# A change to a kernel

A Trainium2 kernel in raw Bass. Each change is traced through the code before it is run; then its result is given, and at the end why.

## The inputs

From the reference program:

~~~python
D_MODEL = 1024
BATCH = 1
SEQ = 512
DEPTH = 1
DEC_BATCH = 1
DEC_SEQ = 512
PAST_LEN = 128
GRID_W = 64
POOL_WINDOWS = (2, 4, 8, 16)
POOL_GROUP = 128
POOL_WIDTH = POOL_GROUP * len(POOL_WINDOWS)
N_HEADS = 8
N_KV_HEADS = 2
HEAD_DIM = 64
Q_WIDTH = N_HEADS * HEAD_DIM
KV_WIDTH = N_KV_HEADS * HEAD_DIM
ROPE_THETA = 10000.0
Q_BLOCK = 128
IN_WIDTH = POOL_WIDTH + Q_WIDTH + 2 * KV_WIDTH + 2 * D_MODEL
N_KEYS = 128
N_EXPERTS = N_KEYS * N_KEYS
PEER_HEADS = 8
PEER_QDIM = 256
PEER_HALF = PEER_QDIM // 2
PEER_TOPK = 16
TOKEN_CHUNK = 128
EPS = 1e-6
kernel_name = "hybrid_pool_gqa_peer_encoder"
_drawn_inputs = setup_inputs
def setup_inputs(seed: int = 0) -> dict:
    key = jax.random.key(seed)
    ks = jax.random.split(key, 17)
    f32 = jnp.float32
    nrm = lambda k, shape: jax.random.normal(k, shape, f32)
    return {
        "x_prompt": nrm(ks[0], (BATCH, SEQ, D_MODEL)),
        "x_sample": nrm(ks[1], (DEC_BATCH, DEC_SEQ, D_MODEL)),
        "g_mix": 1.0 + 0.05 * nrm(ks[2], (DEPTH, D_MODEL)),
        "w_in": nrm(ks[3], (DEPTH, D_MODEL, IN_WIDTH)) * D_MODEL ** -0.5,
        "pool_w": nrm(ks[4], (DEPTH, len(POOL_WINDOWS), POOL_GROUP, POOL_GROUP)) * POOL_GROUP ** -0.5,
        "pool_scale": 1.0 + 0.1 * nrm(ks[5], (DEPTH, POOL_WIDTH)),
        "q_norm": 1.0 + 0.05 * nrm(ks[6], (DEPTH, HEAD_DIM)),
        "k_norm": 1.0 + 0.05 * nrm(ks[7], (DEPTH, HEAD_DIM)),
        "w_pool_out": nrm(ks[8], (DEPTH, POOL_WIDTH, D_MODEL)) * POOL_WIDTH ** -0.5,
        "w_attn_out": nrm(ks[9], (DEPTH, Q_WIDTH, D_MODEL)) * Q_WIDTH ** -0.5,
        "w_out": nrm(ks[10], (DEPTH, D_MODEL, D_MODEL)) * D_MODEL ** -0.5,
        "g_ffn": 1.0 + 0.05 * nrm(ks[11], (DEPTH, D_MODEL)),
        "w_query": nrm(ks[12], (DEPTH, D_MODEL, PEER_HEADS * PEER_QDIM)) * D_MODEL ** -0.5,
        "sub_keys": nrm(ks[13], (DEPTH, PEER_HEADS, 2, N_KEYS, PEER_HALF)) * PEER_HALF ** -0.5,
        "expert_u": nrm(ks[14], (DEPTH, N_EXPERTS, D_MODEL)) * D_MODEL ** -0.5,
        "expert_v": nrm(ks[15], (DEPTH, N_EXPERTS, D_MODEL)) * 0.25,
        "g_final": 1.0 + 0.05 * nrm(ks[16], (D_MODEL,)),
    }
def setup_inputs(seed=0):
    import zlib
    import numpy as np
    out = dict(_drawn_inputs(seed))
    spreads = {}
    factors = {'q_norm': 8.0, 'k_norm': 8.0}
    for name, (base, spread) in spreads.items():
        noise = np.random.default_rng([zlib.crc32(name.encode()), seed]).standard_normal(out[name].shape)
        drawn = base * np.exp(spread * noise) if base else spread * noise
        out[name] = __import__('jax').numpy.asarray(drawn.astype(out[name].dtype))
    for name, factor in factors.items():
        out[name] = (out[name] * factor).astype(out[name].dtype)
    return out
~~~

## The kernel

This version passes the check below. Parts that the changes do not touch are left out, as marked.

~~~python
from contextlib import ExitStack
import concourse.bass as bass
from concourse import mybir
ALU = mybir.AluOpType
ACT = mybir.ActivationFunctionType
AX = mybir.AxisListType
F32 = mybir.dt.float32
U32 = mybir.dt.uint32
P = 128
BATCHES = 2
T = 512
D = 1024
TT = T // P
KD = D // P
WINDOWS = (2, 4, 8, 16)
GROUPS = len(WINDOWS)
HEADS, KV_HEADS, HD = 8, 2, 64
PAIRS = HEADS // KV_HEADS
POOL_W, Q_W, KV_W = GROUPS * P, HEADS * HD, KV_HEADS * HD
# ... lines 20 to 23 left out
PEER_HEADS, N_KEYS, TOPK = 8, 128, 16
HALVES = 2 * PEER_HEADS
EPS = 1e-6
CHUNK = 256
LOWEST = -3.0e38
CAND_RUNS = []
CAND = 0
# ... lines 31 to 37 left out
EDGE = 8
BAND_W = 3 * P + 2 * EDGE
BANKS = 6
WSLOTS = 4
RING = 8
BODY = 2 * RING
# ... lines 44 to 50 stand in the diff
    for k in range(KD):
        yield (b, "hT", k), None
    for c in range(2):
# ... lines 54 to 86 left out
    for k in range(KD):
        yield (b, "h2T", k), None
    for c in range(HALVES // 2):
        for hp in (2 * c, 2 * c + 1):
# ... lines 91 to 96 stand in the diff
        JOB[_job] = len(JOB)
        if _chunk is not None:
            if _chunk not in LAST_JOB:
                CHUNKS.append(_chunk)
            LAST_JOB[_chunk] = _job
# ... lines 102 to 108 stand in the diff
    with ctx:
        def sb(name, shape, dt=F32):
            return ctx.enter_context(nc.sbuf_tensor(name, shape, dt))
        def sem(name):
            return ctx.enter_context(nc.semaphore(name))
        def sems(name, n):
            return [sem(f"{name}{i}") for i in range(n)]
        banks = [ctx.enter_context(nc.psum_tensor(f"bank{i}", [P, 512], F32)) for i in range(BANKS)]
        o_banks = [ctx.enter_context(nc.psum_tensor(f"o_bank{i}", [P, PAIRS, P], F32)) for i in range(2)]
        wslot = sb("wslot", [P, WSLOTS, KD * CHUNK])
        keys_sb = sb("keys_sb", [P, WSLOTS, 2 * N_KEYS])
        region_a = sb("region_a", [P, TT * D])
        region_b = sb("region_b", [P, TT * D])
# ... lines 122 to 136 stand in the diff
        qk_norm_sb = sb("qk_norm_sb", [P, 2, HD])
        g_row = sb("g_row", [P, D])
        idx = sb("idx", [P, BATCHES, TT * SLOTS], U32)
        idx_now = sb("idx_now", [P, 2, RING], U32)
        gate = sb("gate", [P, BATCHES, TT, SLOTS])
        dots = sb("dots", [P, TT * SLOTS])
        dots_now = sb("dots_now", [P, BODY])
        stat = sb("stat", [P, 3, TT])
# ... lines 145 to 148 left out
        xa = region_b[:, :].rearrange("p (t d) -> p t d", t=TT)
        hT = region_a[:, :].rearrange("p (k t) -> p k t", k=KD)
        gate_pool = region_b[:, :].rearrange("p (k t) -> p k t", k=KD)
# ... lines 152 to 165 stand in the diff
        probsT = region_s[:, 3 * T:5 * T].rearrange("p (a s) -> p a s", a=2)
        peer_q = region_s[:, 0:2 * T].rearrange("p (a t) -> p a t", a=2)
        score = region_s[:, 2 * T:6 * T].rearrange("p (a t n) -> p a t n", a=4, t=TT)
# ... lines 169 to 173 left out
        best_at = scratch(TT * HALVES * TOPK // 2).bitcast(mybir.dt.uint16).rearrange(
            "p (t a k) -> p t a k", t=TT, a=HALVES)
        sel_f = scratch(HALVES * TOPK).rearrange("p (a k) -> p a k", a=HALVES)
# ... lines 177 to 182 stand in the diff
        keys_loaded = sems("keys_loaded", WSLOTS)
        x_loaded = sems("x_loaded", TT)
        res_loaded = sem("res_loaded")
        first_loaded, consts_loaded = sem("first_loaded"), sem("consts_loaded")
        g_loaded = sem("g_loaded")
        act_step, dve_step = sem("act_step"), sem("dve_step")
        std_ready = sem("std_ready")
        xr_ready = sem("xr_ready")
        head_sq_ready, head_std_ready, roped = sem("head_sq_ready"), sem("head_std_ready"), sem("roped")
        pool_merged = sem("pool_merged")
        max_ready, exp_ready, probs_ready = sem("max_ready"), sem("exp_ready"), sem("probs_ready")
        merged_ready, x1_ready = sem("merged_ready"), sem("x1_ready")
        std2_ready, h2_ready = sem("std2_ready"), sem("h2_ready")
        halves_done = sem("halves_done")
        top_ready, top_exp = sem("top_ready"), sem("top_exp")
        idx_ready = sem("idx_ready")
        row_landed = sems("row_landed", RING)
# ... lines 200 to 205 stand in the diff
            eng.wait_ge(bank_filled[n % BANKS], n // BANKS + 1)
            return banks[n % BANKS]
        def moved(eng, *job):
            n = JOB[job]
            eng.wait_ge(bank_freed[n % BANKS], n // BANKS + 1)
        def frees(*job):
            return bank_freed[JOB[job] % BANKS]
        block = ctx.enter_context(nc.Block())
        @block.sync
        def _(sp):
# ... lines 216 to 229 left out
            for b in range(BATCHES):
                if b:
                    load_x(b)
                for n, chunk in enumerate(chunk_order(b)):
# ... lines 234 to 253 left out
                    else:
                        w = w_out if name == "out" else w_query
                        src = w[:, c * CHUNK:(c + 1) * CHUNK].rearrange("(k p) n -> p k n", p=P)
                        dst = dst.rearrange("p (k n) -> p k n", k=KD)
                    sp.dma_start(dst, src).then_inc(w_loaded[m % WSLOTS], 16)
                    if name == "query":
                        sp.dma_start(keys_sb[:, m % WSLOTS, :],
                                     keysT[:, c * 2 * N_KEYS:(c + 1) * 2 * N_KEYS]).then_inc(
                                         keys_loaded[m % WSLOTS], 16)
                    if b == 0 and n == 3:
                        sp.dma_start(rope[:], rope_c).then_inc(consts_loaded, 16)
                        sp.dma_start(qk_norm_sb[:, 0, :], q_norm.partition_broadcast(P)).then_inc(consts_loaded, 16)
                        sp.dma_start(qk_norm_sb[:, 1, :], k_norm.partition_broadcast(P)).then_inc(consts_loaded, 16)
                        sp.dma_start(band[:], band_c).then_inc(consts_loaded, 16)
                        sp.dma_start(pool_w_sb[:], pool_w.rearrange("g c d -> c g d")).then_inc(consts_loaded, 16)
                        sp.dma_start(pool_scale_sb[:], pool_scale).then_inc(consts_loaded, 16)
                        sp.dma_start(iota[:], iota_c).then_inc(consts_loaded, 16)
                        sp.dma_start(g_row[:], g_ffn.partition_broadcast(P)).then_inc(g_loaded, 16)
                    if name == "out" and c == 1:
# ... lines 273 to 278 stand in the diff
            count = 0
            for n in range(m % WSLOTS, m + 1, WSLOTS):
                count += 2 if CHUNKS[n][1] == "attn_out" else 1
            eng.wait_ge(w_loaded[m % WSLOTS], 16 * count)
            return m % WSLOTS
        @block.tensor
        def _(pe):
            def fill(*job):
                n = JOB[job]
                if n >= BANKS:
                    pe.wait_ge(bank_freed[n % BANKS], n // BANKS)
                return banks[n % BANKS]
            def done(ins, *job):
                ins.then_inc(bank_filled[JOB[job] % BANKS], 1)
            def turned(job, src):
                bank = fill(*job)
                for t in range(TT):
                    ins = nc.tensor.transpose(bank[:, t * P:(t + 1) * P], src(t), ident[:])
                done(ins, *job)
            def token_major(job, chunk, lhs, tp):
                slot = chunk_landed(pe, chunk)
                w = wslot[:, slot, :].rearrange("p (k n) -> p k n", k=KD)
                bank = fill(*job)
# ... lines 302 to 317 left out
            for b in range(BATCHES):
# ... lines 319 to 412 left out
                pe.wait_ge(merged_ready, KD * (b + 1))
                for c in range(D // CHUNK):
                    for tp in range(2):
# ... lines 416 to 422 stand in the diff
                    for hp in (2 * c, 2 * c + 1):
                        feature_major((b, "query", hp), (b, "query", c), h2T, hp % 2 * P, KD)
# ... lines 425 to 427 left out
                    for hp in (2 * c, 2 * c + 1):
                        moved(pe, b, "query", hp)
                        bank = fill(b, "keys", hp)
                        for t in range(TT):
                            ins = nc.tensor.matmul(bank[:, t * P:(t + 1) * P],
                                                   peer_q[:, hp % 2, t * P:(t + 1) * P],
# ... lines 434 to 439 stand in the diff
            def link(ins):
                n_act[0] += 1
                ins.then_inc(act_step, 1)
                act.wait_ge(act_step, n_act[0])
            def move(dst, job, func=ACT.Identity, scale=1.0, view=None):
                bank = filled(act, *job)
                src = bank[:] if view is None else view(bank)
                nc.scalar.activation(dst, src, func, scale=scale).then_inc(frees(*job), 1)
            def norm1(b):
                if b:
                    act.wait_ge(idx_ready, TT * b)
                for t in range(TT):
                    act.wait_ge(x_loaded[t], 16 * (b + 1))
                    link(nc.scalar.activation(junk, xa[:, t, :], ACT.Square, accum_out=stat[:, 0, t:t + 1]))
                nc.scalar.activation(stat[:, 0, :], stat[:, 0, :], ACT.Sqrt, bias=eps[:],
                                     scale=1.0 / D).then_inc(std_ready, 1)
            def projections(b):
# ... lines 457 to 460 left out
                pair = lambda bank: bank[:].rearrange("p (t n) -> p t n", t=2)
# ... lines 462 to 509 left out
            def norm2(b):
                for t in range(TT):
                    act.wait_ge(x1_ready, b * 8 + 8)
                    link(nc.scalar.activation(junk, x1s[b][:, t, :], ACT.Square, accum_out=stat[:, 1, t:t + 1]))
                nc.scalar.activation(stat[:, 1, :], stat[:, 1, :], ACT.Sqrt, bias=eps[:],
                                     scale=1.0 / D).then_inc(std2_ready, 1)
            def queries(b):
                for k in range(KD):
                    move(h2T[:, k, :], (b, "h2T", k))
                for c in range(HALVES // 2):
                    for hp in (2 * c, 2 * c + 1):
                        move(peer_q[:, hp % 2, :], (b, "query", hp))
                    for hp in (2 * c, 2 * c + 1):
                        if hp >= 4:
                            act.wait_ge(halves_done, b * HALVES + hp - 3)
                        move(score[:, hp % 4, :, :], (b, "keys", hp),
                             view=lambda bank: bank[:].rearrange("p (t n) -> p t n", t=TT))
            def gate_exp(b, t):
                act.wait_ge(top_ready, b * TT + t + 1)
# ... lines 529 to 539 stand in the diff
                act.dma_start(ys[b][0, t * P:(t + 1) * P, :], x1s[b][:, t, :]).then_inc(y_stored, 16)
            act.wait_ge(dve_step, 1)
            norm1(0)
# ... lines 543 to 546 left out
            queries(0)
            for t in range(TT):
                gate_exp(0, t)
# ... lines 550 to 564 stand in the diff
        @block.gpsimd
# ... lines 566 to 573 stand in the diff
                                n0 = i * BODY + base + t * SLOTS + half * RING
                                pool.wait_ge(rows_used, n0 + 1)
                                pool.sem_inc(slot_ok, 1)
                                nc.gpsimd.tensor_copy(
                                    idx_now[:, half, :],
                                    idx[:, b, bass.ds(i * BODY + t * SLOTS + half * RING, RING)]).then_inc(idx_staged, 1)
                                pool.wait_ge(idx_staged, (i * 2 + half + 1) + (base + t * SLOTS) // RING)
                                for r in range(RING):
                                    pool.wait_ge(rows_used, n0 + r + 1)
                                    pool.sem_inc(slot_ok, 1)
                                    nc.gpsimd.indirect_dma_start(
                                        ring[:, r, :], None, table,
                                        bass.IndirectOffsetOnAxis(ap=idx_now[:, half, r:r + 1], axis=0)).then_inc(row_landed[r], 16)
        @block.vector
        def _(dve):
            n_dve = [0]
            def step(ins):
                n_dve[0] += 1
                ins.then_inc(dve_step, 1)
            def sync():
                dve.wait_ge(dve_step, n_dve[0])
            def link(ins):
                step(ins)
                sync()
            def norm1(b):
                dve.wait_ge(std_ready, b + 1)
                link(nc.vector.reciprocal(stat[:, 0, :], stat[:, 0, :]))
                for t in range(TT):
                    nc.vector.tensor_scalar(xa[:, t, :], xa[:, t, :], stat[:, 0, t:t + 1], None,
                                            ALU.mult).then_inc(xr_ready, 1)
# ... lines 604 to 641 left out
            def pool_out(b):
                for d in range(KD):
                    bank = filled(dve, b, "pool_out", d)
                    nc.vector.tensor_tensor(merged[:, d, :], gate_pool[:, d, :], bank[:],
                                            ALU.mult).then_inc(frees(b, "pool_out", d), 1)
# ... lines 647 to 660 left out
            def attention(b, first, last):
                if first == 0:
                    row_max(b, 0)
                for i in range(first, last):
                    if i + 1 < n_att:
                        row_max(b, i + 1)
                    normalise(b, i)
            def attn_out(b, first, last):
                for d in range(first, last):
                    moved(dve, b, "gate_attn", d)
                    bank = filled(dve, b, "attn_out", d)
                    g = gate_attn[:, d % 2, :]
                    nc.vector.tensor_tensor(g, g, bank[:], ALU.mult).then_inc(frees(b, "attn_out", d), 1)
                    moved(dve, b, "attn_out", d)
                    nc.vector.tensor_tensor(merged[:, d, :], merged[:, d, :], g, ALU.add).then_inc(merged_ready, 1)
            def out(b):
                dve.wait_ge(res_loaded, 16 * (b + 1))
                for c in range(D // CHUNK):
                    for tp in range(2):
                        bank = filled(dve, b, "out", c, tp)
                        x = x1s[b][:, 2 * tp:2 * tp + 2, c * CHUNK:(c + 1) * CHUNK]
                        ins = nc.vector.tensor_tensor(x, x, bank[:].rearrange("p (t n) -> p t n", t=2), ALU.add)
                        ins.then_inc(frees(b, "out", c, tp), 1)
                for c in range(D // CHUNK):
                    for tp in range(2):
                        moved(dve, b, "out", c, tp)
                dve.sem_inc(x1_ready, 8)
            def norm2(b):
                if b == 0:
                    dve.wait_ge(g_loaded, 16)
# ... lines 691 to 698 stand in the diff
                for t in range(TT):
                    step(nc.vector.max(best[:, t, hp, 0:8], s[:, t, :]))
# ... lines 701 to 710 left out
                for t in range(TT):
                    ins = nc.vector.max_index(best_at[:, t, hp, 8:16], best[:, t, hp, 8:16], s[:, t, :])
                ins.then_inc(halves_done, 1)
            def candidates(out, first, second):
                for a, rows, cols, off in CAND_RUNS:
                    dst = out[:, :, off:off + rows * cols]
# ... lines 717 to 726 left out
            def merge(b, t):
# ... lines 728 to 756 left out
                found = sel_f[:, PEER_HEADS:, :]
                link(nc.vector.tensor_copy(pos, pos_i))
# ... lines 759 to 765 stand in the diff
                nc.vector.tensor_copy(idx[:, b, t * SLOTS:(t + 1) * SLOTS].rearrange("p (h k) -> p h k", k=TOPK),
                                      found).then_inc(idx_ready, 1)
                link(nc.vector.tensor_copy(cand[:, :, 0:1], top[:, :, 0:1]))
                nc.vector.tensor_tensor(top, top, cand[:, :, 0:1].to_broadcast([P, PEER_HEADS, TOPK]),
                                        ALU.subtract).then_inc(top_ready, 1)
                dve.wait_ge(top_exp, b * TT + t + 1)
# ... lines 772 to 803 stand in the diff
                link(nc.vector.reciprocal(stat[:, 2, t:t + 1], stat[:, 2, t:t + 1]))
                nc.vector.scalar_tensor_tensor(out=x1s[b][:, t, :], in0=x1s[b][:, t, :], scalar=stat[:, 2, t:t + 1],
                                               in1=g_row[:], op0=ALU.mult, op1=ALU.mult).then_inc(y_ready, 1)
            step(nc.vector.memset(eps[:], EPS))
            dve.sem_inc(rows_used, RING)
# ... lines 809 to 813 left out
            out(0)
            norm2(0)
# ... lines 816 to 844 stand in the diff
    s, t = np.arange(T)[:, None], np.arange(T)[None, :]
    for g, w in enumerate(WINDOWS):
        lo, hi = np.clip(t - w // 2, 0, T), np.clip(t + w - w // 2, 0, T)
        m = ((s >= lo) & (s < hi)) / (hi - lo).astype(np.float32) - (s == t)
        for kind, tile in enumerate((0, 1, TT - 1)):
# ... lines 850 to 856 left out
    for axis, pos in enumerate((tok // GRID_W, tok % GRID_W)):
        ang = pos.astype(np.float32)[:, :, None] * inv.astype(np.float32)
# ... lines 859 to 865 stand in the diff
    import numpy as np
    import concourse.bacc as bacc
# ... lines 868 to 870 left out
    arrays = {
        "x_prompt": a["x_prompt"], "x_sample": a["x_sample"], "w_in": a["w_in"][0], "pool_w": a["pool_w"][0],
        "w_pool_out": a["w_pool_out"][0], "w_attn_out": a["w_attn_out"][0], "w_out": a["w_out"][0],
# ... lines 874 to 879 stand in the diff
    }
    nc = bacc.Bacc("TRN2", target_bir_lowering=False, num_devices=1)
# ... lines 882 to 891 left out
~~~

## The check

Each version is built for the chip and then run in the instruction-level simulator with its race detector on. The run must end, and the outputs must be finite and agree with the reference within bounds. A version can fail by a data race, a semaphore race, a deadlock, NaN or inf, wrong values, a read of memory that it has not written, or a refusal by the build. The simulator fills memory that was never written with NaN and refuses most reads of bytes that still belong to an earlier tile.

## Change 1, to the kernel above

~~~diff
--- before.py
+++ after.py
@@ -44,7 +44,19 @@
 SUB = 2 * BODY
 SLOTS = PEER_HEADS * TOPK
 SUBS = SLOTS // SUB
-PHASE = TT * SLOTS
+GATHERED = (TT, 1)
+DENSE = TT - GATHERED[1]
+DENSE_T = DENSE * P
+PHASE_START = {(0, 0): 0, (0, 1): GATHERED[0] * SLOTS, (1, 0): 2 * GATHERED[0] * SLOTS,
+               (1, 1): (2 * GATHERED[0] + GATHERED[1]) * SLOTS}
+BLOCK = 32
+BLOCKS = DENSE_T // BLOCK
+OH_RING = 8
+COLS_BESIDE = {(0, 1): 6, (1, 0): 4, (1, 1): 4}
+COLS_START = {(0, 1): 0}
+COLS_START[(1, 0)] = COLS_START[(0, 1)] + GATHERED[0] * SUBS * COLS_BESIDE[(0, 1)]
+COLS_START[(1, 1)] = COLS_START[(1, 0)] + GATHERED[1] * SUBS * COLS_BESIDE[(1, 0)]
+assert COLS_START[(1, 1)] + GATHERED[1] * SUBS * COLS_BESIDE[(1, 1)] == N_KEYS
 def attention_steps():
     return [(t, j, half) for t in range(TT) for j in range(PAIRS) for half in range(KV_HEADS)]
 def jobs_of(b):
@@ -91,6 +103,8 @@
             yield (b, "query", hp), (b, "query", c)
         for hp in (2 * c, 2 * c + 1):
             yield (b, "keys", hp), (b, "query", c)
+    for t in range(GATHERED[b], TT):
+        yield (b, "chosen", t), None
 JOB, CHUNKS, LAST_JOB = {}, [], {}
 for _b in range(BATCHES):
     for _job, _chunk in jobs_of(_b):
@@ -102,7 +116,7 @@
 def chunk_order(b):
     return [c for c in CHUNKS if c[0] == b]
 def encoder_kernel(nc, x_prompt, x_sample, w_in, pool_w, w_pool_out, w_attn_out, w_out, w_query,
-                   keysT, expert_u, expert_v, g_mix, pool_scale, q_norm, k_norm, g_ffn, g_final,
+                   keysT, expert_u, expert_v, expert_uT, g_mix, pool_scale, q_norm, k_norm, g_ffn, g_final,
                    ident_c, band_c, rope_c, iota_c, y_prompt, y_sample):
     xs, ys = (x_prompt, x_sample), (y_prompt, y_sample)
     ctx = ExitStack()
@@ -122,15 +136,14 @@
         region_c = sb("region_c", [P, TT * D])
         h2 = sb("h2", [P, TT, D])
         ring = sb("ring", [P, RING, D])
-        region_p = sb("region_p", [P, TT * POOL_W])
-        region_m = sb("region_m", [P, GROUPS * T])
+        region_p = sb("region_p", [P, TT * POOL_W + GROUPS * T])
         region_q = sb("region_q", [P, TT * QKV_W + 2 * QK_HEADS * HD])
         region_s = sb("region_s", [P, 6 * T])
         gate_attn = sb("gate_attn", [P, 2, T])
         ident = sb("ident", [P, P])
         band = sb("band", [P, GROUPS, BAND_W])
         rope = sb("rope", [P, TT, 2, HD])
-        iota = sb("iota", [P, CAND])
+        iota = sb("iota", [P, P])
         pool_w_sb = sb("pool_w_sb", [P, GROUPS, P])
         g_mix_sb = sb("g_mix_sb", [P, KD])
         pool_scale_sb = sb("pool_scale_sb", [P, GROUPS])
@@ -152,14 +165,16 @@
         merged = gate_pool
         h2T = gate_pool
         x1s = [r[:, :].rearrange("p (t d) -> p t d", t=TT) for r in (region_c, region_a)]
-        pool_in = region_p[:, :].rearrange("p (t c) -> p t c", t=TT)
-        attnT = region_p[:, :].rearrange("p (j t) -> p j t", j=PAIRS)
-        pooledT = region_m[:, :].rearrange("p (g t) -> p g t", g=GROUPS)
-        qT = region_m[:, :].rearrange("p (j t) -> p j t", j=PAIRS)
+        region_p0, region_p1 = region_p[:, 0:TT * POOL_W], region_p[:, TT * POOL_W:]
+        pool_in = region_p0.rearrange("p (t c) -> p t c", t=TT)
+        attnT = region_p0.rearrange("p (j t) -> p j t", j=PAIRS)
+        pooledT = region_p1.rearrange("p (g t) -> p g t", g=GROUPS)
+        qT = region_p1.rearrange("p (j t) -> p j t", j=PAIRS)
         qkv = region_q[:, 0:TT * QKV_W].rearrange("p (t n) -> p t n", t=TT)
         rope1 = region_q[:, TT * QKV_W:TT * QKV_W + QK_HEADS * HD]
         rope2 = region_q[:, TT * QKV_W + QK_HEADS * HD:]
-        junk = region_q[:, 0:D]
+        junk, last_junk = region_q[:, 0:D], region_p[:, 0:D]
+        h2_to_turn = [h2, region_q[:, 0:TT * D].rearrange("p (t d) -> p t d", t=TT)]
         mixedT = region_s[:, 0:GROUPS * T].rearrange("p (g t) -> p g t", g=GROUPS)
         kT = region_s[:, 0:T]
         probs = region_s[:, T:3 * T].rearrange("p (a s) -> p a s", a=2)
@@ -177,6 +192,21 @@
         cand = scratch(PEER_HEADS * CAND).rearrange("p (h n) -> p h n", h=PEER_HEADS)
         cand_id = scratch(PEER_HEADS * CAND).rearrange("p (h n) -> p h n", h=PEER_HEADS)
         match = scratch(TOPK * CAND)
+        chosen = region_s[:, 0:3 * DENSE_T].rearrange("p (a t) -> p a t", a=3)
+        parts = region_s[:, 3 * DENSE_T:5 * DENSE_T].rearrange("p (t a n) -> p t a n", t=DENSE, a=2)
+        part_u = region_s[:, 5 * DENSE_T:5 * DENSE_T + SLOTS].bitcast(U32)
+        one_hot_i = keys_sb[:, :, :].rearrange("p a (b n) -> p (a b) n", n=P)
+        one_hot_j = gate_attn[:, :, :].rearrange("p a (b n) -> p (a b) n", n=P)
+        blocks = [region_q[:, 0:N_KEYS * BLOCK], region_p[:, 0:N_KEYS * BLOCK]]
+        weight_dram = nc.dram_tensor("expert_weights", (P, BLOCKS, N_KEYS, BLOCK), F32, kind="Internal").ap()
+        u_cols = [wslot[:, n, 0:D].rearrange("p (k i) -> p k i", k=KD) for n in range(2)]
+        v_cols = [wslot[:, 2 + n, 0:D] for n in range(2)]
+        UNIT = 3 * DENSE_T
+        weights_in = [region_s[:, n * UNIT:(n + 1) * UNIT] for n in range(2)]
+        hidden = [region_q[:, n * DENSE_T:(n + 1) * DENSE_T] for n in range(2)]
+        dense_out = banks
+        dense_in = [o[:, :, :].rearrange("p a b -> p (a b)")
+                    for o in o_banks]
         bank_filled, bank_freed = sems("bank_filled", BANKS), sems("bank_freed", BANKS)
         o_filled, o_freed = sems("o_filled", 2), sems("o_freed", 2)
         w_loaded = sems("w_loaded", WSLOTS)
@@ -200,6 +230,13 @@
         rows_used = sem("rows_used")
         idx_staged, slot_ok = sem("idx_staged"), sem("slot_ok")
         dots_saved, gelu_ready = sem("dots_saved"), sem("gelu_ready")
+        parts_ready, one_hot_ready = sem("parts_ready"), sem("one_hot_ready")
+        block_filled, block_freed = sems("block_filled", 2), sems("block_freed", 2)
+        block_moved, block_stored = sem("block_moved"), sems("block_stored", 2)
+        u_loaded, v_loaded, weights_loaded = sems("u_loaded", 2), sems("v_loaded", 2), sems("weights_loaded", 2)
+        col_filled, col_moved = sem("col_filled"), sem("col_moved")
+        hidden_ready, col_added = sem("hidden_ready"), sem("col_added")
+        dense_added = sem("dense_added")
         std3_ready, y_ready, y_stored = sem("std3_ready"), sem("y_ready"), sem("y_stored")
         def filled(eng, *job):
             n = JOB[job]
@@ -273,6 +310,47 @@
                         load_residual(b)
             sp.wait_ge(h2_ready, BATCHES * TT)
             sp.dma_start(g_row[:], g_final.partition_broadcast(P)).then_inc(g_loaded, 16)
+            for n in range(BLOCKS):
+                sp.wait_ge(block_moved, 8 * (n + 1))
+                sp.dma_start(weight_dram[:, n, :, :].rearrange("i j t -> i (j t)"),
+                             blocks[n % 2]).then_inc(block_stored[n % 2], 16)
+            for n in range(2):
+                sp.wait_ge(block_stored[n], 16 * BLOCKS // 2)
+            def load_column(j, q, waits):
+                if waits:
+                    sp.wait_ge(col_filled, j - 1)
+                sp.dma_start(u_cols[q].rearrange("p k i -> p (k i)").unsqueeze(1),
+                             expert_uT[:, bass.ds(j, 1), :]).then_inc(u_loaded[q], 16)
+                if waits:
+                    sp.wait_ge(col_added, j + 1)
+                sp.dma_start(v_cols[q].unsqueeze(1),
+                             expert_v.rearrange("(i j) d -> i j d", j=N_KEYS)[:, bass.ds(j, 1), :]).then_inc(
+                                 v_loaded[q], 16)
+            def load_weights(j, cols, u, waits):
+                if waits:
+                    sp.wait_ge(hidden_ready, j - cols)
+                sp.dma_start(weights_in[u][:, 0:cols * DENSE_T].rearrange("p (b j t) -> p b j t", j=cols, t=BLOCK),
+                             weight_dram[:, :, bass.ds(j, cols), :]).then_inc(weights_loaded[u], 16)
+            first = True
+            for key in COLS_BESIDE:
+                cols = COLS_BESIDE[key] // 2
+                count = GATHERED[key[0]] * SUBS
+                j0 = COLS_START[key]
+                def both(base, waits, waits_w):
+                    for u in range(2):
+                        load_weights(base + u * cols, cols, u, waits_w)
+                        for c in range(cols):
+                            q = (u * cols + c) % 2
+                            load_column(base + u * cols + c, q, waits or u * cols + c >= 2)
+                if first:
+                    both(j0, False, False)
+                    with sp.Fori(1, count) as i:
+                        both(i * (2 * cols) + j0, True, True)
+                else:
+                    sp.wait_ge(hidden_ready, j0)
+                    with sp.Fori(0, count) as i:
+                        both(i * (2 * cols) + j0, True, True)
+                first = False
         FIRST_ALL, CONSTS_ALL = 2 * 16, 7 * 16
         def chunk_landed(eng, chunk):
             m = CHUNKS.index(chunk)
@@ -416,7 +494,7 @@
                         token_major((b, "out", c, tp), (b, "out", c), merged, tp)
                 pe.wait_ge(h2_ready, TT * (b + 1))
                 for k in range(KD):
-                    turned((b, "h2T", k), lambda t: h2[:, t, k * P:(k + 1) * P])
+                    turned((b, "h2T", k), lambda t: h2_to_turn[b][:, t, k * P:(k + 1) * P])
                 for k in range(KD):
                     moved(pe, b, "h2T", k)
                 for c in range(HALVES // 2):
@@ -434,6 +512,57 @@
                                                    keys_sb[:, m % WSLOTS, hp % 2 * N_KEYS:(hp % 2 + 1) * N_KEYS],
                                                    start=True, stop=True)
                         done(ins, b, "keys", hp)
+            b = 1
+            for t in range(GATHERED[b], TT):
+                pe.wait_ge(parts_ready, t - GATHERED[b] + 1)
+                bank = fill(b, "chosen", t)
+                for a, src in enumerate((parts[:, t - GATHERED[b], 0, :], parts[:, t - GATHERED[b], 1, :],
+                                         gate[:, b, t, :])):
+                    ins = nc.tensor.transpose(bank[:, a * P:(a + 1) * P], src, ident[:])
+                done(ins, b, "chosen", t)
+            for n in range(2):
+                pe.sem_inc(block_filled[n], 1)
+            pe.sem_inc(col_added, 2)
+            with pe.Fori(0, DENSE_T // OH_RING) as i:
+                for r in range(OH_RING):
+                    pe.wait_ge(one_hot_ready, i * OH_RING + r + 1)
+                    if r % 4 == 0:
+                        pe.wait_ge(block_freed[r // 4], i + 1)
+                    ins = nc.tensor.matmul(dense_in[r // 4][:, r % 4 * P:(r % 4 + 1) * P], one_hot_i[:, r, :],
+                                           one_hot_j[:, r, :], start=True, stop=True)
+                    if r % 4 == 3:
+                        ins.then_inc(block_filled[r // 4], 1)
+            def take_column(j, q, turn):
+                pe.wait_ge(u_loaded[q], turn * 16)
+                if isinstance(j, int) and j < 2:
+                    for n in range(2):
+                        pe.wait_ge(block_freed[n], DENSE_T // OH_RING + 1)
+                else:
+                    pe.wait_ge(col_moved, j - 1)
+                for k in range(KD):
+                    ins = nc.tensor.matmul(dense_in[q][:, 0:DENSE_T], u_cols[q][:, k, :],
+                                           h2T[:, k, T - DENSE_T:T], start=(k == 0), stop=(k == KD - 1))
+                ins.then_inc(col_filled, 1)
+            def add_column(j, q, turn, start=False, stop=False):
+                pe.wait_ge(v_loaded[q], turn * 16)
+                pe.wait_ge(hidden_ready, j + 1)
+                for t in range(DENSE):
+                    for n in range(2):
+                        ins = nc.tensor.matmul(dense_out[2 * t + n][:], hidden[q][:, t * P:(t + 1) * P],
+                                               v_cols[q][:, n * 512:(n + 1) * 512], start=start, stop=stop,
+                                               skip_group_check=True)
+                ins.then_inc(col_added, 1)
+            take_column(0, 0, 1)
+            take_column(1, 1, 1)
+            for t in range(GATHERED[b], TT):
+                moved(pe, b, "chosen", t)
+            add_column(0, 0, 1, start=True)
+            with pe.Fori(0, (N_KEYS - 2) // 2) as i:
+                take_column(i * 2 + 2, 0, i + 2)
+                add_column(i * 2 + 1, 1, i + 1)
+                take_column(i * 2 + 3, 1, i + 2)
+                add_column(i * 2 + 2, 0, i + 2)
+            add_column(N_KEYS - 1, 1, N_KEYS // 2, stop=True)
         @block.scalar
         def _(act):
             n_act = [0]
@@ -529,11 +658,43 @@
                 g = gate[:, b, t, :]
                 nc.scalar.activation(g, g, ACT.Exp).then_inc(top_exp, 1)
             def gelu(b):
-                act.wait_ge(dots_saved, (b + 1) * PHASE // BODY)
-                nc.scalar.activation(dots[:], dots[:], ACT.Gelu).then_inc(gelu_ready, 1)
+                act.wait_ge(dots_saved, sum(GATHERED[:b + 1]) * SLOTS // BODY)
+                d = dots[:, 0:GATHERED[b] * SLOTS]
+                nc.scalar.activation(d, d, ACT.Gelu).then_inc(gelu_ready, 1)
+            def store_weights():
+                for t in range(GATHERED[1], TT):
+                    c = chosen[:, :, (t - GATHERED[1]) * P:(t - GATHERED[1] + 1) * P]
+                    move(c, (1, "chosen", t), view=lambda bank: bank[:, 0:3 * P].rearrange("p (a t) -> p a t", a=3))
+                for n in range(2):
+                    act.sem_inc(block_freed[n], 1)
+                def pair(turn, stored):
+                    for n in range(2):
+                        if stored is not None:
+                            act.wait_ge(block_stored[n], stored)
+                        dst = blocks[n].rearrange("p (j t) -> p t j", t=BLOCK)
+                        for q in range(BLOCK // 4):
+                            act.wait_ge(block_filled[q % 2], turn + (n * BLOCK // 8 + q // 2 + 2))
+                            nc.scalar.activation(dst[:, 4 * q:4 * q + 4, :],
+                                                 dense_in[q % 2].rearrange("p (t j) -> p t j", t=4),
+                                                 ACT.Identity).then_inc(block_freed[q % 2], 1)
+                            act.wait_ge(block_freed[q % 2], turn + (n * BLOCK // 8 + q // 2 + 2))
+                            act.sem_inc(block_moved, 1)
+                pair(0, None)
+                with act.Fori(1, BLOCKS // 2) as i:
+                    pair(i * (2 * BLOCK // 8), i * 16)
+            def hidden_columns(first, count):
+                with act.Fori(0, count // 2) as i:
+                    for q in range(2):
+                        j = i * 2 + (first + q)
+                        act.wait_ge(col_filled, j + 1)
+                        act.wait_ge(col_added, j + 1)
+                        nc.scalar.activation(hidden[q], dense_in[q][:, 0:DENSE_T], ACT.Gelu).then_inc(col_moved, 1)
             def finish(b, t):
-                act.wait_ge(rows_used, RING + (2 * b + 1) * PHASE + (t + 1) * SLOTS)
-                link(nc.scalar.activation(junk, x1s[b][:, t, :], ACT.Square, accum_out=stat[:, 2, t:t + 1]))
+                if t < GATHERED[b]:
+                    act.wait_ge(rows_used, RING + PHASE_START[b, 1] + (t + 1) * SLOTS)
+                else:
+                    act.wait_ge(dense_added, t - GATHERED[b] + 1)
+                link(nc.scalar.activation(last_junk, x1s[b][:, t, :], ACT.Square, accum_out=stat[:, 2, t:t + 1]))
                 nc.scalar.activation(stat[:, 2, t:t + 1], stat[:, 2, t:t + 1], ACT.Sqrt, bias=eps[:],
                                      scale=1.0 / D).then_inc(std3_ready, 1)
                 act.wait_ge(y_ready, b * TT + t + 1)
@@ -550,15 +711,21 @@
             norm1(1)
             projections(1)
             attention(1)
-            gelu(0)
             gates(1)
             norm2(1)
             queries(1)
             for t in range(TT):
                 gate_exp(1, t)
+            store_weights()
+            gelu(0)
+            for n in range(2):
+                act.wait_ge(block_stored[n], 16 * BLOCKS // 2)
+            hidden_columns(0, COLS_START[1, 0])
             for t in range(TT):
                 finish(0, t)
+            hidden_columns(COLS_START[1, 0], COLS_START[1, 1] - COLS_START[1, 0])
             gelu(1)
+            hidden_columns(COLS_START[1, 1], N_KEYS - COLS_START[1, 1])
             for t in range(TT):
                 finish(1, t)
             act.wait_ge(y_stored, 16 * BATCHES * TT)
@@ -566,8 +733,8 @@
         def _(pool):
             for b in range(BATCHES):
                 for phase, table in enumerate((expert_u, expert_v)):
-                    base = (2 * b + phase) * PHASE
-                    for t in range(TT):
+                    base = PHASE_START[b, phase]
+                    for t in range(GATHERED[b]):
                         pool.wait_ge(idx_ready, b * TT + t + 1)
                         with pool.Fori(0, SLOTS // BODY) as i:
                             for half in range(2):
@@ -691,8 +858,13 @@
                 dve.wait_ge(std2_ready, b + 1)
                 link(nc.vector.reciprocal(stat[:, 1, :], stat[:, 1, :]))
                 for t in range(TT):
-                    nc.vector.scalar_tensor_tensor(out=h2[:, t, :], in0=x1s[b][:, t, :], scalar=stat[:, 1, t:t + 1],
-                                                   in1=g_row[:], op0=ALU.mult, op1=ALU.mult).then_inc(h2_ready, 1)
+                    nc.vector.scalar_tensor_tensor(out=h2_to_turn[b][:, t, :], in0=x1s[b][:, t, :],
+                                                   scalar=stat[:, 1, t:t + 1], in1=g_row[:], op0=ALU.mult,
+                                                   op1=ALU.mult).then_inc(h2_ready, 1)
+                if b:
+                    dve.wait_ge(h2_ready, TT * (b + 1))
+                    for t in range(GATHERED[b]):
+                        link(nc.vector.tensor_copy(h2[:, t, :], h2_to_turn[b][:, t, :]))
             def top_halves(b, hp):
                 moved(dve, b, "keys", hp)
                 s = score[:, hp % 4]
@@ -759,7 +931,7 @@
                 for h in range(PEER_HEADS):
                     hit = match.rearrange("p (k n) -> p k n", n=CAND)
                     link(nc.vector.tensor_tensor(hit, pos[:, h, :].unsqueeze(2).to_broadcast([P, TOPK, CAND]),
-                                                 iota[:].unsqueeze(1).to_broadcast([P, TOPK, CAND]), ALU.is_equal))
+                                                 iota[:, 0:CAND].unsqueeze(1).to_broadcast([P, TOPK, CAND]), ALU.is_equal))
                     link(nc.vector.tensor_tensor(hit, hit, cand_id[:, h:h + 1, :].to_broadcast([P, TOPK, CAND]),
                                                  ALU.mult))
                     link(nc.vector.tensor_reduce(found[:, h, :], hit, AX.X, ALU.add))
@@ -772,32 +944,83 @@
                 link(nc.vector.tensor_reduce(cand[:, :, 0], top, AX.X, ALU.add))
                 link(nc.vector.reciprocal(cand[:, :, 0], cand[:, :, 0]))
                 link(nc.vector.tensor_tensor(top, top, cand[:, :, 0:1].to_broadcast([P, PEER_HEADS, TOPK]), ALU.mult))
-            def dot_rows(b, t, sub):
-                base = 2 * b * PHASE + t * SLOTS + sub * SUB
-                with dve.Fori(0, SUB // BODY) as i:
-                    for s in range(BODY):
-                        r = s % RING
-                        dve.wait_ge(row_landed[r], (i * 2 + (base // RING + s // RING + 1)) * 16)
-                        nc.vector.tensor_tensor_reduce(ring[:, r, :], ring[:, r, :], h2[:, t, :], 1.0, 0.0, ALU.mult,
-                                                       ALU.add, dots_now[:, s:s + 1]).then_inc(rows_used, 1)
-                    dve.wait_ge(rows_used, i * BODY + (RING + base + BODY))
-                    nc.vector.tensor_copy(dots[:, bass.ds(i * BODY + (t * SLOTS + sub * SUB), BODY)],
-                                          dots_now[:]).then_inc(dots_saved, 1)
-                    dve.wait_ge(dots_saved, i + ((b * PHASE + t * SLOTS + sub * SUB) // BODY + 1))
+            def weigh_column(j, cols, u, c):
+                q = (u * cols + c) % 2
+                dve.wait_ge(col_moved, j + 1)
+                w = weights_in[u][:, 0:cols * DENSE_T].rearrange("p (b j t) -> p b j t", j=cols, t=BLOCK)
+                h = hidden[q].rearrange("p (b t) -> p b t", t=BLOCK)
+                nc.vector.tensor_tensor(h, h, w[:, :, c, :], ALU.mult).then_inc(hidden_ready, 1)
+            def rows_and_columns(b, phase, t, i, take_row, first=0):
+                start = PHASE_START[b, phase] + t * SLOTS + first * SUB
+                beside = COLS_BESIDE.get((b, phase), 0)
+                for s in range(SUB):
+                    r = s % RING
+                    dve.wait_ge(row_landed[r], (i * (SUB // RING) + (start // RING + s // RING + 1)) * 16)
+                    take_row(i, s, r, start)
+                    if beside and (s + 1) * beside // SUB > s * beside // SUB:
+                        n = s * beside // SUB
+                        cols = beside // 2
+                        j = i * beside + (COLS_START[b, phase] + t * SUBS * beside + n)
+                        if n % cols == 0:
+                            before = UNITS_BEFORE[b, phase] + t * SUBS
+                            dve.wait_ge(weights_loaded[n // cols], (i + (before + 1)) * 16)
+                        weigh_column(j, cols, n // cols, n % cols)
+            UNITS_BEFORE = {(0, 1): 0, (1, 0): GATHERED[0] * SUBS,
+                            (1, 1): GATHERED[0] * SUBS + GATHERED[1] * SUBS}
+            def dot_rows(b, t, first, count):
+                dots_before = b * GATHERED[0] * SLOTS // BODY + (t * SLOTS + first * SUB) // BODY
+                def take(i, s, r, start):
+                    nc.vector.tensor_tensor_reduce(ring[:, r, :], ring[:, r, :], h2[:, t, :], 1.0, 0.0, ALU.mult,
+                                                   ALU.add, dots_now[:, s % BODY:s % BODY + 1]).then_inc(rows_used, 1)
+                    if s % BODY == BODY - 1:
+                        dve.wait_ge(rows_used, i * SUB + (RING + start + s + 1))
+                        at0 = t * SLOTS + first * SUB + s + 1 - BODY
+                        nc.vector.tensor_copy(dots[:, bass.ds(i * SUB + at0, BODY)],
+                                              dots_now[:]).then_inc(dots_saved, 1)
+                        dve.wait_ge(dots_saved, i * (SUB // BODY) + (dots_before + s // BODY + 1))
+                with dve.Fori(0, count) as i:
+                    rows_and_columns(b, 0, t, i, take, first)
             def weigh(b):
                 dve.wait_ge(gelu_ready, b + 1)
-                link(nc.vector.tensor_tensor(dots[:], dots[:], gate[:, b].rearrange("p t n -> p (t n)"), ALU.mult))
-            def add_rows(b, t, sub):
-                base = (2 * b + 1) * PHASE + t * SLOTS + sub * SUB
-                with dve.Fori(0, SUB // BODY) as i:
-                    for s in range(BODY):
-                        r = s % RING
-                        dve.wait_ge(row_landed[r], (i * 2 + (base // RING + s // RING + 1)) * 16)
-                        dve.wait_ge(rows_used, i * BODY + (RING + base + s))
-                        nc.vector.scalar_tensor_tensor(
-                            out=x1s[b][:, t, :], in0=ring[:, r, :],
-                            scalar=dots[:, bass.ds(i * BODY + (t * SLOTS + sub * SUB + s), 1)],
-                            in1=x1s[b][:, t, :], op0=ALU.mult, op1=ALU.add).then_inc(rows_used, 1)
+                n = GATHERED[b]
+                d = dots[:, 0:n * SLOTS]
+                link(nc.vector.tensor_tensor(d, d, gate[:, b, 0:n].rearrange("p t n -> p (t n)"), ALU.mult))
+            def add_rows(b, t):
+                def take(i, s, r, start):
+                    dve.wait_ge(rows_used, i * SUB + (RING + start + s))
+                    nc.vector.scalar_tensor_tensor(
+                        out=x1s[b][:, t, :], in0=ring[:, r, :],
+                        scalar=dots[:, bass.ds(i * SUB + (t * SLOTS + s), 1)],
+                        in1=x1s[b][:, t, :], op0=ALU.mult, op1=ALU.add).then_inc(rows_used, 1)
+                with dve.Fori(0, SUBS) as i:
+                    rows_and_columns(b, 1, t, i, take)
+            def split_ids(t):
+                ids = idx[:, 1, t * SLOTS:(t + 1) * SLOTS]
+                for a, (op, imm) in enumerate(((ALU.logical_shift_right, 7), (ALU.bitwise_and, N_KEYS - 1))):
+                    link(nc.vector.tensor_scalar(part_u, ids, imm, None, op))
+                    link(nc.vector.tensor_copy(parts[:, t - GATHERED[1], a, :], part_u))
+                dve.sem_inc(parts_ready, 1)
+            def one_hots(block):
+                if block == 0:
+                    for t in range(GATHERED[1], TT):
+                        moved(dve, 1, "chosen", t)
+                with dve.Fori(0, BLOCK // OH_RING) as i:
+                    for r in range(OH_RING):
+                        n = i * OH_RING + (block * BLOCK + r)
+                        col = bass.ds(n, 1)
+                        if r % 4 == 0:
+                            dve.wait_ge(block_filled[r // 4], i + (block * BLOCK // OH_RING + 1))
+                        nc.vector.tensor_scalar(one_hot_i[:, r, :], iota[:], chosen[:, 0, col], None, ALU.is_equal)
+                        nc.vector.tensor_scalar(one_hot_j[:, r, :], iota[:], chosen[:, 1, col], chosen[:, 2, col],
+                                                ALU.is_equal, ALU.mult).then_inc(one_hot_ready, 1)
+            def add_dense():
+                dve.wait_ge(col_added, N_KEYS + 2)
+                for t in range(GATHERED[1], TT):
+                    for n in range(2):
+                        x = x1s[1][:, t, n * 512:(n + 1) * 512]
+                        step(nc.vector.tensor_tensor(x, x, dense_out[2 * (t - GATHERED[1]) + n][:], ALU.add))
+                    sync()
+                    dve.sem_inc(dense_added, 1)
             def finish(b, t):
                 dve.wait_ge(g_loaded, 32)
                 dve.wait_ge(std3_ready, b * TT + t + 1)
@@ -816,29 +1039,35 @@
             for hp in range(HALVES):
                 top_halves(0, hp)
             merge(0, 0)
-            between_dots = ([lambda t=t: merge(0, t) for t in range(1, TT)]
-                            + [lambda: norm1(1), None, lambda: rotate(1), lambda: pool_out(1)]
-                            + [lambda i=i: attention(1, 4 * i, 4 * i + 4) for i in range(8)])
-            between_sums = ([None, lambda: (attn_out(1, 0, KD), out(1)), lambda: norm2(1)]
-                            + [lambda i=i: (top_halves(1, 2 * i), top_halves(1, 2 * i + 1)) for i in range(8)]
-                            + [lambda t=t: merge(1, t) for t in range(TT)])
+            between_dots = [
+                [lambda: merge(0, 1)], [lambda: merge(0, 2)], [lambda: merge(0, 3), lambda: norm1(1)],
+                [lambda: rotate(1)], [lambda: pool_out(1)],
+                *[[lambda i=i: attention(1, 8 * i, 8 * i + 8)] for i in range(4)],
+                [lambda: attn_out(1, 0, KD), lambda: out(1)], [lambda: norm2(1)],
+                *[[lambda i=i, h=h: top_halves(1, 4 * i + h) for h in range(4)] for i in range(4)],
+                [lambda t=t: merge(1, t) for t in range(TT)],
+            ]
             for n in range(TT * SUBS):
-                dot_rows(0, n // SUBS, n % SUBS)
-                if n < len(between_dots) and between_dots[n]:
-                    between_dots[n]()
+                dot_rows(0, n // SUBS, n % SUBS, 1)
+                for piece in between_dots[n]:
+                    piece()
+            for t in range(GATHERED[1], TT):
+                split_ids(t)
+            for block in range(BLOCKS):
+                one_hots(block)
             weigh(0)
-            for n in range(TT * SUBS):
-                add_rows(0, n // SUBS, n % SUBS)
-                if n < len(between_sums) and between_sums[n]:
-                    between_sums[n]()
+            for t in range(TT):
+                add_rows(0, t)
             for t in range(TT):
                 finish(0, t)
-            for n in range(TT * SUBS):
-                dot_rows(1, n // SUBS, n % SUBS)
+            for t in range(GATHERED[1]):
+                dot_rows(1, t, 0, SUBS)
             weigh(1)
-            for t in range(TT):
-                for sub in range(SUBS):
-                    add_rows(1, t, sub)
+            for t in range(GATHERED[1]):
+                add_rows(1, t)
+                finish(1, t)
+            add_dense()
+            for t in range(GATHERED[1], TT):
                 finish(1, t)
 def shape_constants(np):
     band = np.zeros((P, GROUPS, BAND_W), np.float32)
@@ -859,7 +1088,7 @@
         rope[:, :, 0, axis] = np.cos(ang)[:, :, None]
         rope[:, :, 1, axis, 0] = -np.sin(ang)
         rope[:, :, 1, axis, 1] = np.sin(ang)
-    iota = np.broadcast_to(np.arange(CAND, dtype=np.float32), (P, CAND))
+    iota = np.broadcast_to(np.arange(P, dtype=np.float32), (P, P))
     return {"ident_c": np.eye(P, dtype=np.float32), "band_c": band,
             "rope_c": rope.reshape(P, TT, 2, HD), "iota_c": np.ascontiguousarray(iota)}
 def kernel(**inputs):
@@ -874,6 +1103,7 @@
         "w_query": a["w_query"][0],
         "keysT": a["sub_keys"][0].reshape(HALVES * N_KEYS, P).T,
         "expert_u": a["expert_u"][0], "expert_v": a["expert_v"][0],
+        "expert_uT": a["expert_u"][0].reshape(N_KEYS, N_KEYS, KD, P).transpose(3, 1, 2, 0).reshape(P, N_KEYS, D),
         "g_mix": columns(a["g_mix"][0], KD), "pool_scale": columns(a["pool_scale"][0], GROUPS),
         "q_norm": a["q_norm"][0], "k_norm": a["k_norm"][0], "g_ffn": a["g_ffn"][0], "g_final": a["g_final"],
         **shape_constants(np),
~~~

### Trace

**1. The hunks, in order.**
- Constants: GATHERED (4,1), DENSE 3, DENSE_T 384, BLOCKS 12, PHASE_START, COLS_BESIDE/START.
- jobs_of: "chosen" jobs for b=1, t=1..3. New input `expert_uT`.
- Buffers: region_m joins region_p; iota becomes [P,P]; batch 1's h2 goes in region_q; views are laid over region_s, keys_sb, gate_attn, wslot, region_q, region_p and both PSUM sets; a DRAM tensor and 20 semaphores are added.
- SP: block stores, then column and weight loads. PE: chosen transposes, one-hot matmuls, columns. ACT: store_weights, hidden_columns, moved gelu, new finish wait.
- Pool: fewer tiles. DVE: h2 copy, columns between rows, split_ids, one_hots, add_dense, rescheduling.
- Host: iota, expert_uT.

**2. Constants and sizes.** PHASE_START is 0, 512, 1024, 1152. COLS_START is 0, 96, 112, and 112+16=128 meets the assert. region_p is 4096 words, exactly blocks[1] (128·32); region_q is 3072+1280=4352, above 4096. In region_s, chosen is 0:1152, parts 1152:1920, part_u 1920:2048; the weights units are 0:1152 and 1152:2304 of 3072. keys_sb and gate_attn each give 8×128.

**3. Is there space?** The printed bytes per partition are: wslot 32768, keys 4096, regions a-c 49152, h2 16384, ring 32768, region_p 16384, region_q 17408, region_s 12288, gate_attn 4096, ident 512, band 6400, rope 2048, iota 512, pool_w 2048, g_mix and pool_scale 48, qk_norm 512, g_row 4096, idx 4096, idx_now 64, gate 4096, dots 2048, dots_now 64, stat 48. They sum to 211,936. The Trainium skill gives about 208 KiB usable on trn2, 212,992. Four lines of small tensors are left out, so the total cannot be closed; only iota's widening adds bytes, under 512.

**4. The rescheduled dot phase.** between_dots has 5+4+2+4+1=16 entries for n=0..15. Does norm2(1) at n=10 destroy h2 still needed by batch 0? It writes region_q, and only h2[:,0] is copied; dot_rows(0,0,·) ended at n=3 and later trips read tiles 2 and 3. The copy waits `h2_ready` ≥ 8. ACT's junk shares region_q, but its squares precede std2_ready, for which DVE waits. PE turns `h2_to_turn[1]` before any keys job, and top_halves waits for keys. ACT's gelu(0) now follows store_weights while DVE reaches weigh(0) only after one_hots, so there is no cycle.

**5. Rows and ring.** For (0,0), i=0, s=31: row_landed[7] must reach (start//8+4)·16, right for the fourth use. At s=15 the wait is RING+start+16, then dots_now is copied and dots_saved waited for before reuse. dots_saved reaches 32 for gelu(0) and 40 for gelu(1). For b=1 phase 1 the base 1152 is 144 uses per slot, matching Pool's `(base + t * SLOTS) // RING`.

**6. split_ids and chosen.** part_u and parts overlap old scores; DVE has consumed them, and its `moved(keys)` waits cover ACT's writes. Each op is linked before the next reuses part_u. chosen overlaps peer_q, whose last PE readers precede the keys banks ACT has moved. PE transposes only after parts_ready 1, 2, 3, by when gate is normalised and linked. Three 128-column transposes fill 384 of 512 words.

**7. One-hot pipeline.** Initial values: block_filled 1 each, block_freed 1 each. Trip 0: DVE r=0 waits filled[0]≥1; PE r=0 waits one_hot_ready≥1 and freed[0]≥1; at r=3 filled[0] becomes 2. ACT q=0 waits 2 and makes freed[0] 2. PE trip 1 waits 2; DVE trip 1 waits filled[0]≥2 before overwriting slots 0-3. Last PE trip i=47 needs freed≥48; ACT's last pair has turn 40, n=1, q//2=3, so 40+4+3+2=49. take_column then asks for 49. Does an early `act.sem_inc(block_freed)` admit PE too soon? one_hot_ready follows DVE's `moved(dve, 1, "chosen", t)`, which closes it.

**8. Block stores.** block_moved rises 8 per block. Block 2 reuses blocks[0] only after block_stored[0]≥16; block 10 needs 80. Six stores per parity give 96, awaited by SP before any load and by ACT before hidden overwrites region_q. The stores also lie downstream of all query and one-hot matmuls, so the wslot and weights_in overlays are free. Every word of weight_dram is written.

**9. Columns, first trips.** SP loads unit 0 and columns 0, 1. Column 2: u waits col_filled≥1; v waits col_added≥3, which is the initial 2 plus column 0. PE takes 0 and 1, adds 0 after hidden_ready≥1, then takes 2 after col_moved≥1. Unit 1 is loaded after column 0 is added, before DVE needs n=3 at s=21. With beside 6 the columns fall at s=5, 10, 15, 21, 26, 31, n=0..5. The next load_weights(6) waits hidden_ready≥3, which frees unit 0.

**10. The key boundary: can SP starve PE?** SP waits hidden_ready≥96 before loading column 96, and PE's i=47 begins with take_column(96), before add 95. Column 95 was taken at i=46; ACT moves it with col_added≥96, met because add 94 also fell in i=46 (97). DVE therefore weighs 95 without add 95, and SP proceeds. Column 97's v waits 98, met after add 95. The 112 boundary repeats this. Unit counts before the later keys are 16 and 20, matching the SP loads. The final trip i=62 takes 126 and 127 and adds 125 and 126; add 127 uses turn 64.

**11. Hidden reuse.** ACT for j waits col_added≥j+1, meaning column j-2 is added. DVE's product is complete because add_column waits hidden_ready. PE alternates o_banks 0 and 1 and waits col_moved≥j-1, so ACT and PE are not together in one bank.

**12. Accumulation in banks.** dense_out[2t+n] covers 0..5 once each. The Trainium skill says `first_mm` clears the whole bank's bits; each bank holds one group, started by column 0. Three banks are freed through `moved(chosen)`; the others held keys, drained before DVE's parts_ready. No other matmul enters them before add_dense, which waits col_added≥130.

**13. Layout and values.** expert_uT is (p, j, k, i), so u_cols[:,k,:] gives out[i, token] against h2T columns 128:512. Id>>7 is i and id&127 is j; the one-hot product sums gate over slots. v rows i·128+j match. The h and w views are both (p, 12, 32).

**14. Tails.** Could ACT's finish(0) between hidden ranges hang? All 96 columns are then moved, and DVE's sums need only those. gelu(1) follows columns 96-111, all weighed during dot_rows(1). For b=1, tile 0 waits rows_used 8+1152+128, the others dense_added 1..3. last_junk lies in region_p, away from hidden.

**15. Operands.** DVE takes at most one PSUM tensor input, and its paired SBUF inputs start at partition 0. PE output of 384 or 512 words fits a bank. Scratch placement is in left-out lines and remains a small uncertainty.

**16. Weighing.** No printed line yields a fault. The riskiest new access is hidden[q] with its rotating weight buffers; `act.wait_ge(col_added, j + 1)` and `sp.wait_ge(hidden_ready, j - cols)` close it. The remaining doubts are the close SBUF total and unseen lines. The forecast is a pass.

Verdict before the run: it passes the check (chance of passing: 79 in 100).

### Result

The version passed the check.

## Why change 1 passed

A near version failed with a data race:

~~~text
PsumBankConflict: PSUM bank conflict (core 0): Activation READ(o_bank0) and the earlier PE WRITE(o_bank0) both use PSUM bank 6, partitions 0-31, and nothing orders them: the earlier instruction is PE instruction #2189 and engine Activation is only synchronized with PE instructions through #2185.
Prior Instruction I-3443 :  PE Matmult wait:S[one_hot_ready]>=R[PE_tmp_3440] out=[dt.float32@o_bank0_set+384:[[512, 128], [1, 128]]] in=[dt.float32@gate_attn_set+384:[[1024, 128], [1, 128]], dt.float32@keys_sb_set+384:[[1024, 128], [1, 128]]] start_tensor_calc=True stop_tensor_calc=True tile_size=(128, 128) tile_position=(0, 0)  update:S[one_hot_used]++1
[cut]
~~~

From that version to this one (the hunks that bear on the fault; 3 others are left out):

~~~diff
--- before.py
+++ after.py
@@ -521,5 +521,6 @@
                     ins = nc.tensor.transpose(bank[:, a * P:(a + 1) * P], src, ident[:])
                 done(ins, b, "chosen", t)
-            pe.sem_inc(one_hot_used, OH_RING)
+            for n in range(2):
+                pe.sem_inc(block_filled[n], 1)
             pe.sem_inc(col_added, 2)
             with pe.Fori(0, DENSE_T // OH_RING) as i:
@@ -530,7 +531,6 @@
                     ins = nc.tensor.matmul(dense_in[r // 4][:, r % 4 * P:(r % 4 + 1) * P], one_hot_i[:, r, :],
                                            one_hot_j[:, r, :], start=True, stop=True)
-                    ins.then_inc(one_hot_used, 1)
                     if r % 4 == 3:
-                        pe.sem_inc(block_filled[r // 4], 1)
+                        ins.then_inc(block_filled[r // 4], 1)
             def take_column(j, q, turn):
                 pe.wait_ge(u_loaded[q], turn * 16)
@@ -674,5 +674,5 @@
                         dst = blocks[n].rearrange("p (j t) -> p t j", t=BLOCK)
                         for q in range(BLOCK // 4):
-                            act.wait_ge(block_filled[q % 2], turn + (n * BLOCK // 8 + q // 2 + 1))
+                            act.wait_ge(block_filled[q % 2], turn + (n * BLOCK // 8 + q // 2 + 2))
                             nc.scalar.activation(dst[:, 4 * q:4 * q + 4, :],
                                                  dense_in[q % 2].rearrange("p (t j) -> p t j", t=4),
@@ -1009,5 +1009,6 @@
                         n = i * OH_RING + (block * BLOCK + r)
                         col = bass.ds(n, 1)
-                        dve.wait_ge(one_hot_used, n + 1)
+                        if r % 4 == 0:
+                            dve.wait_ge(block_filled[r // 4], i + (block * BLOCK // OH_RING + 1))
                         nc.vector.tensor_scalar(one_hot_i[:, r, :], iota[:], chosen[:, 0, col], None, ALU.is_equal)
                         nc.vector.tensor_scalar(one_hot_j[:, r, :], iota[:], chosen[:, 1, col], chosen[:, 2, col],
~~~

The easiest break is the hand-off of `o_bank0` and `o_bank1` from the one-hot matmuls to Activation. The signal must mean that the fourth matmul has finished, not that it has been issued. The line `ins.then_inc(block_filled[r // 4], 1)` keeps it right: the increment belongs to the r=3 or r=7 matmul. `block_filled` starts at 1, so Activation's first wait is for 2, reached only when that matmul completes.

The near version wrote `pe.sem_inc(block_filled[r // 4], 1)` after the matmul and put `one_hot_used` on the matmul itself. Its message names PE instruction #2189 writing at `o_bank0_set+384`, the r=3 slice since 3·128=384, with update `S[one_hot_used]++1`. Activation was synchronized with PE only through #2185.

The deciding rule is in the Trainium skill's PSUM page: a sequencer increment can fire once earlier instructions are dispatched, so with no wait or drain between, the increment must be attached to the engine instruction, here the r=3 or r=7 matmul. The message shows the same missing order.

The same attached count now releases the one-hot slots to DVE, since `dve.wait_ge(block_filled[r // 4], i + (block * BLOCK // OH_RING + 1))` asks for the previous group of four. The return path holds through `.then_inc(block_freed[q % 2], 1)` on Activation's read.

On a chip. No chip run of this version is shown, and a pass in the simulator leaves that open.

The trace in hindsight. The forecast was right, and step 7 decided it by running the one-hot counts: 1, 2, and 49 at the end, which recount correctly. One detail of step 12 is false: the three banks that take no "chosen" job did not all hold keys. With BANKS = 6, the last six jobs are query 15, keys 14, keys 15 and the three "chosen" jobs, so one of those banks last held query 15. Its conclusion stands, because PE waits in `moved(pe, b, "query", hp)` for that bank to be moved before it runs keys 15. Step 7 says "at r=3 filled[0] becomes 2" but does not say that the increment rides on the matmul, which is the fact the near version lacked; so the real risk was counted rather than argued. Step 16 named `hidden[q]` as the riskiest access instead. Step 3's printed sum of 211,936 recounts, but its total and step 15's scratch placement rested on left-out lines; the pass settles that the build accepts the space.

To carry over. When a change hands PSUM from PE to another engine, check that the semaphore increment is attached to the last matmul of the group, not issued by a separate `sem_inc` after it with no covering wait or drain between. Then recount every wait on that semaphore, including its initial value.
